# A change to a kernel

A Trainium2 kernel in raw Bass for eight cores. Each change is traced through the code before it is run; then its result is given, and at the end why.

## The inputs

From the reference program:

~~~python
D_MODEL = 1024
BATCH = 8
SEQ = 4096
DEPTH = 2
PLE_DIM = 256
N_MIXERS = 2
N_GLA_LAYERS = (DEPTH + 1) // 2
N_SWA_LAYERS = DEPTH // 2
GLA_HEADS = 4
GLA_DK = D_MODEL // 2 // GLA_HEADS
GLA_DV = D_MODEL // GLA_HEADS
GLA_LOWRANK = 16
GLA_TAU = 16.0
GLA_CHUNK = 64
GLA_IN_COLS = 2 * GLA_HEADS * GLA_DK + 2 * GLA_HEADS * GLA_DV + GLA_LOWRANK
SWA_HEAD_DIM = 64
SWA_Q_HEADS = D_MODEL // SWA_HEAD_DIM
SWA_KV_HEADS = 4
SWA_WINDOW = 128
SWA_BLOCK = 128
SWA_IN_COLS = (SWA_Q_HEADS + 2 * SWA_KV_HEADS) * SWA_HEAD_DIM
D_FF = 4 * D_MODEL
DEEPNORM_ALPHA = (2.0 * DEPTH) ** 0.25
DEEPNORM_BETA = (8.0 * DEPTH) ** -0.25
LN_EPS = 1e-5
RMS_EPS = 1e-5
kernel_name = 'hybrid_gla_swa_sink_deepnorm'
def setup_inputs(seed: int = 0) -> dict:
    key = jax.random.key(seed)
    ks = jax.random.split(key, 22)
    nrm = jax.random.normal
    f32 = jnp.float32
    D = D_MODEL
    x = nrm(ks[0], (BATCH, SEQ, D), f32)
    p = nrm(ks[1], (DEPTH, BATCH, SEQ, PLE_DIM), f32)
    gla_w_in = nrm(ks[2], (N_GLA_LAYERS, D, GLA_IN_COLS), f32) * D ** -0.5
    gla_w_gk_up = nrm(ks[3], (N_GLA_LAYERS, GLA_LOWRANK, GLA_HEADS * GLA_DK), f32) * GLA_LOWRANK ** -0.5
    gla_b_gk = 0.1 * nrm(ks[4], (N_GLA_LAYERS, GLA_HEADS * GLA_DK), f32)
    gla_norm_g = 1.0 + 0.02 * nrm(ks[5], (N_GLA_LAYERS, GLA_DV), f32)
    gla_w_out = nrm(ks[6], (N_GLA_LAYERS, GLA_HEADS * GLA_DV, D), f32) * (GLA_HEADS * GLA_DV) ** -0.5 * DEEPNORM_BETA
    swa_w_qkv = nrm(ks[7], (N_SWA_LAYERS, D, SWA_IN_COLS), f32) * D ** -0.5
    swa_b_qkv = 0.02 * nrm(ks[8], (N_SWA_LAYERS, SWA_IN_COLS), f32)
    swa_sinks = 0.5 * nrm(ks[9], (N_SWA_LAYERS, SWA_Q_HEADS), f32)
    swa_w_out = nrm(ks[10], (N_SWA_LAYERS, SWA_Q_HEADS * SWA_HEAD_DIM, D), f32) * (SWA_Q_HEADS * SWA_HEAD_DIM) ** -0.5 * DEEPNORM_BETA
    swa_b_out = 0.02 * nrm(ks[11], (N_SWA_LAYERS, D), f32)
    mlp_w_up = nrm(ks[12], (DEPTH, D, D_FF), f32) * D ** -0.5
    mlp_w_down = nrm(ks[13], (DEPTH, D_FF, D), f32) * D_FF ** -0.5 * DEEPNORM_BETA
    ln1_g = 1.0 + 0.02 * nrm(ks[14], (DEPTH, D), f32)
    ln1_b = 0.02 * nrm(ks[15], (DEPTH, D), f32)
    ln2_g = 1.0 + 0.02 * nrm(ks[16], (DEPTH, D), f32)
    ln2_b = 0.02 * nrm(ks[17], (DEPTH, D), f32)
    ple_w_proj = nrm(ks[18], (DEPTH, PLE_DIM, D), f32) * PLE_DIM ** -0.5
    ple_w_gate = nrm(ks[19], (DEPTH, D, D), f32) * D ** -0.5
    ple_b_gate = 0.02 * nrm(ks[20], (DEPTH, D), f32)
    return {'x': x, 'p': p,
            'gla_w_in': gla_w_in, 'gla_w_gk_up': gla_w_gk_up, 'gla_b_gk': gla_b_gk,
            'gla_norm_g': gla_norm_g, 'gla_w_out': gla_w_out,
            'swa_w_qkv': swa_w_qkv, 'swa_b_qkv': swa_b_qkv, 'swa_sinks': swa_sinks,
            'swa_w_out': swa_w_out, 'swa_b_out': swa_b_out,
            'mlp_w_up': mlp_w_up, 'mlp_w_down': mlp_w_down,
            'ln1_g': ln1_g, 'ln1_b': ln1_b, 'ln2_g': ln2_g, 'ln2_b': ln2_b,
            'ple_w_proj': ple_w_proj, 'ple_w_gate': ple_w_gate, 'ple_b_gate': ple_b_gate}
~~~

## The kernel

This version passes the check below. Parts that the changes do not touch are left out, as marked.

~~~python
from contextlib import ExitStack
import numpy as np
import concourse.bass as bass
import concourse.mybir as mybir
from concourse.bass_utils import run_bass_kernel_spmd
F32 = mybir.dt.float32
BF16 = mybir.dt.bfloat16
AF = mybir.ActivationFunctionType
ALU = mybir.AluOpType
ENGS = ["pe", "dve", "act", "pool", "sp"]
D = 1024
SEQ = 4096
NB = 8
G = 512
NT = G // 128
UW = 4096
ALPHA = float((2.0 * 2) ** 0.25)
LN_EPS = 1e-5
RMS_EPS = 1e-5
GLA_TAU = 16.0
# ... lines 21 to 26 stand in the diff
    count = [0]
    def __init__(self):
        self.i = None
# ... lines 30 to 38 stand in the diff
        self.writes = tuple(r.name if isinstance(r, Bank) else r for r in writes)
        self.dma_key = dma_key
# ... lines 41 to 46 stand in the diff
        self.ready = None
        self.rank = 0
        self.seq = 0
        self.token = None
        self.signal = False
        self.clock = None
        self.waits = None
        self.t0 = 0.0
        self.t1 = 0.0
class Until:
    def __init__(self, ready):
        self.ready = ready
# ... lines 59 to 65 stand in the diff
        self.ops = {e: [] for e in ENGS}
        self.last_w = {}
        self.readers = {}
        self.order = []
        self.free = {e: 0.0 for e in ENGS}
        self.dma_free = 0.0
        self.bank_free = {b: 0.0 for b in range(nbanks)}
        self.bank_users = {b: [] for b in range(nbanks)}
# ... lines 74 to 79 stand in the diff
                o.deps[id(w)] = w
            if r.startswith("ps"):
                for rd in self.readers.get(r, ()):
                    o.soft[id(rd)] = rd
        for r in o.writes:
            w = self.last_w.get(r)
            if w is not None:
                o.deps[id(w)] = w
            for rd in self.readers.get(r, ()):
                o.deps[id(rd)] = rd
        for r in o.reads:
            self.readers.setdefault(r, []).append(o)
        for r in o.writes:
            self.last_w[r] = o
# ... lines 94 to 96 left out
    def dep_time(self, o, eng):
        t = 0.0
        for ds in (o.deps, o.soft):
            for d in ds.values():
                e = d.t1 + (0.0 if d.eng == eng and d.dma_key is None else self.HOP)
# ... lines 102 to 104 left out
    def start_of(self, o):
        if o.ready is None:
            for ds in (o.deps, o.soft):
                for d in ds.values():
                    if not d.done:
                        return None
            for d in o.after:
                if not d.done:
                    return None
            o.ready = [(f, self.dep_time(o, f[0])) for f in o.forms]
        bank_t = 0.0
        if o.fill:
            if len(self.bank_free) < len(o.fill):
                return None
            bank_t = sorted(self.bank_free.values())[len(o.fill) - 1] + self.HOP
        best = None
        for f, t in o.ready:
            s = max(t, bank_t, self.free[f[0]])
            if best is None or s + f[2] < best[0]:
                best = (s + f[2], s, f)
        o.eng, o.fn, o.cost = best[2]
        return best[1]
    def commit(self, o, t0):
        for b in o.fill:
            i = min(self.bank_free, key=lambda k: (self.bank_free[k], k))
            del self.bank_free[i]
            b.i = i
            for u in self.bank_users[i]:
                o.deps[id(u)] = u
            self.bank_users[i] = []
        o.t0 = t0
        if o.dma_key is not None:
            self.free[o.eng] = t0 + 0.06
            self.dma_free = max(self.dma_free, t0) + o.cost / self.DMA_RATE
            o.t1 = self.dma_free + self.DMA_LAT
        else:
            self.free[o.eng] = t0 + o.cost
# ... lines 142 to 147 stand in the diff
                if u is not None:
                    us[id(u)] = u
            self.bank_users[b.i] = list(us.values())
        self.ops[o.eng].append(o)
        self.order.append(o)
    def op(self, eng, fn, reads=(), writes=(), cost=0.2, dma_key=None):
        o = Op([(eng, fn, cost)], reads, writes, dma_key)
        self.name(o)
        self.commit(o, self.start_of(o))
        return o
    def add(self, gen, rank, early=0.0):
        self.streams.append([rank, gen, None, [], early, False])
    def run(self):
        while True:
            moved = True
            while moved:
                moved = False
                for s in self.streams:
                    while not s[5] and len(s[3]) < self.WINDOW:
                        if s[2] is None:
# ... lines 168 to 173 left out
                        if isinstance(rq, Until):
                            if not rq.ready():
                                break
                        else:
                            self.name(rq)
                            s[3].append(rq)
# ... lines 180 to 182 left out
            for s in self.streams:
                behind = False
                for o in s[3]:
# ... lines 186 to 192 left out
                    key = (t, o.rank, s[0], o.seq)
# ... lines 194 to 202 left out
    def plan(self):
        for o in self.order:
            deps = dict(o.deps)
# ... lines 206 to 212 left out
        for o in self.order:
            if o.dma_key is not None:
                key = "d_" + str(o.dma_key)
                counts[key] = counts.get(key, 0) + 16
                o.token = (key, counts[key])
            elif o.signal:
                key = "e_" + o.eng
# ... lines 220 to 255 left out
    def emit_engine(self, eng, h, sems):
        for o in self.ops[eng]:
# ... lines 258 to 260 left out
            if o.token is not None:
                k, v = o.token
                ins.then_inc(sems[k], 16 if o.dma_key is not None else 1)
class Ring:
    def __init__(self, name, slots, units):
        self.name = name
        self.slots = slots
        self.units = units
        self.loaded = 0
        self.taken = 0
        self.used = set()
# ... lines 272 to 296 left out
L0_N = 26
L1_UNITS = dict(q=0, kv=2, wo=3, up=5, dn=13, gt=21)
L1_N = 23
UNITS = (L0_UNITS, L1_UNITS)
NU = L0_N + L1_N
# ... lines 302 to 304 left out
def prep_shared(inp):
# ... lines 306 to 321 left out
    wpj = np.stack([_tm(f(inp["ple_w_proj"][l]), 512) for l in range(2)])
# ... lines 323 to 336 left out
    for l in range(2):
        for nm in ("ln1_g", "ln1_b", "ln2_g", "ln2_b"):
            cols.append(f(inp[nm][l]).reshape(8, 128).T)
    small = np.ascontiguousarray(np.concatenate(cols, axis=1))
    assert small.shape[1] == SM_W, small.shape
    bgr = np.ascontiguousarray(f(inp["ple_b_gate"]))
    return dict(ws=ws, wpj=wpj, lnr=lnr, bor=bor, wgl=wgl, wgu=wgu, small=small, bgr=bgr)
def prep_core(x, p):
    T = x.shape[0]
    ng = T // G
    xt = np.ascontiguousarray(x.reshape(ng, G, 8, 128).transpose(0, 3, 2, 1)).reshape(ng, 128, 8 * G)
    pt = np.ascontiguousarray(p.reshape(2, ng, G, 2, 128).transpose(0, 1, 4, 3, 2)).reshape(2, ng, 128, 2 * G)
    return dict(x=np.ascontiguousarray(x), xt=xt, pt=pt)
def job_of(j):
    return (j // 4) * 2 + (j % 2), (j // 2) % 2
def build_nc(n_groups=8):
    T = n_groups * G
    NJ = 2 * n_groups
    nc = bass.Bass("TRN2", target_bir_lowering=False, dynamic_dma_scratch_size=8192)
    x_d = nc.dram_tensor("x", [T, D], F32, kind="ExternalInput").ap()
    xt_d = nc.dram_tensor("xt", [n_groups, 128, 8 * G], F32, kind="ExternalInput").ap()
    pt_d = nc.dram_tensor("pt", [2, n_groups, 128, 2 * G], F32, kind="ExternalInput").ap()
    ws_d = nc.dram_tensor("ws", [NU, 128, UW], F32, kind="ExternalInput").ap()
    wpj_d = nc.dram_tensor("wpj", [2, 128, 2048], F32, kind="ExternalInput").ap()
    lnr_d = nc.dram_tensor("lnr", [4, 128, 2 * D], F32, kind="ExternalInput").ap()
    bor_d = nc.dram_tensor("bor", [128, D], F32, kind="ExternalInput").ap()
    wgl_d = nc.dram_tensor("wgl", [128, 128], F32, kind="ExternalInput").ap()
    wgu_d = nc.dram_tensor("wgu", [16, 512], F32, kind="ExternalInput").ap()
    sm_d = nc.dram_tensor("small", [128, SM_W], F32, kind="ExternalInput").ap()
# ... lines 366 to 371 stand in the diff
    with st:
        def sb(name, shape, dt):
            return st.enter_context(nc.sbuf_tensor(name, shape, dt))
        h_tok = [sb(f"h{c}", [128, NT, D], F32) for c in range(2)]
        xT = [sb(f"xT{c}", [128, 8, G], BF16) for c in range(2)]
        hid = sb("hid", [128, 32, G], BF16)
        mring = [sb(f"mring{i}", [128, UW], BF16) for i in range(3)]
        sring = [sb(f"sring{i}", [128, UW], BF16) for i in range(3)]
        NAR = 33
        ar = sb("ar", [128, NAR * 512], BF16)
        fbuf = [sb(f"fbuf{i}", [128, G], F32) for i in range(4)]
        tmpa = [sb(f"tmpa{i}", [128, G], F32) for i in range(2)]
        lnr = sb("lnr_sb", [128, 2, D], F32)
        xnb = sb("xnb", [128, NT, D], BF16)
        S_f = sb("S_f", [128, 4, 256], F32)
        S_b = [sb(f"S_b{i}", [128, 4, 256], BF16) for i in range(2)]
        pT = sb("pT", [128, 2, G], BF16)
        wpj = sb("wpj_sb", [128, 2048], BF16)
# ... lines 390 to 397 left out
        rmask = sb("rmask", [128, G], BF16)
        nbgk = sb("nbgk", [128, 4], F32)
        esink = sb("esink", [128, 8], F32)
        mv = [sb(f"mv{c}", [128, NT, 2], F32) for c in range(2)]
        bst = [sb(f"bst{c}", [128, NT, 12], F32) for c in range(2)]
        lnv = [sb(f"lnv{c}", [128, NT], F32) for c in range(2)]
        rstd = [sb(f"rstd{c}", [128, NT], F32) for c in range(2)]
        nmr = [sb(f"nmr{c}", [128, NT], F32) for c in range(2)]
        ebl = sb("ebl", [128, 4, NT], F32)
# ... lines 407 to 413 left out
        def hn(c, t, hs=(0, 1)):
            return [f"h{c}_{t}_{hf}" for hf in hs]
        def xn(c, ts=range(NT), kcs=range(8)):
            return [f"xT{c}_{t}_{kc}" for t in ts for kc in kcs]
        qtT = [blk(hd) for hd in range(4)]
        ktT = [blk(4 + hd) for hd in range(4)]
        A_Q, A_K, A_V, A_G, A_KH, A_KHT, A_A, A_GKL, A_OG = 0, 4, 8, 16, 24, 26, 28, 30, 31
        v_tok = lambda t, hd: ar[:, (A_V + t * 2) * 512 + hd * 256:(A_V + t * 2) * 512 + (hd + 1) * 256]
        og = ar[:, A_OG * 512:(A_OG + 2) * 512]
        gkl = ar[0:16, A_GKL * 512:(A_GKL + 1) * 512]
# ... lines 424 to 431 stand in the diff
        S.op("pool", lambda h: h.dma_start(out=wgl[:].rearrange("p k j -> p (k j)"), in_=wgl_d[:, :]), writes=["wgl"], dma_key="c1", cost=1e5)
        S.op("pool", lambda h: h.dma_start(out=wub[0:16, 0:512], in_=wgu_d[:, :]), writes=["wub"], dma_key="c2", cost=1e5)
        S.op("pool", lambda h: h.dma_start(out=wub[32:33, :], in_=bgr_d[0:1, :]), writes=["wub0"], dma_key="c3", cost=1e4)
        S.op("pool", lambda h: h.dma_start(out=wub[64:65, :], in_=bgr_d[1:2, :]), writes=["wub1"], dma_key="c4", cost=1e4)
        S.op("sp", lambda h: h.dma_start(out=lnr[:, 0, :], in_=bor_d[:, :]), writes=["lnr"], dma_key="c5", cost=5e5)
        S.op("dve", lambda h: h.memset(identb[:], 1.0), writes=["identb"])
        S.op("pool", lambda h: h.affine_select(out=identb[:], in_=identb[:], pattern=[[-1, 128]], compare_op=ALU.is_equal, fill=0.0, base=0, channel_multiplier=1), reads=["identb"], writes=["identb"])
        S.op("dve", lambda h: h.memset(onesb[:], 1.0), writes=["onesb"])
        S.op("dve", lambda h: h.memset(mask2[:], 1.0), writes=["mask2"])
        S.op("pool", lambda h: h.affine_select(out=mask2[:, 0, :], in_=mask2[:, 0, :], pattern=[[-1, 128]], compare_op=ALU.is_gt, fill=0.0, base=0, channel_multiplier=1), reads=["mask2"], writes=["mask2"])
        S.op("pool", lambda h: h.affine_select(out=mask2[:, 1, :], in_=mask2[:, 1, :], pattern=[[1, 128]], compare_op=ALU.is_ge, fill=0.0, base=0, channel_multiplier=-1), reads=["mask2"], writes=["mask2"])
        S.op("dve", lambda h: h.memset(rmask[:], 1.0), writes=["rmask"])
        for t in range(NT):
            S.op("dve", lambda h, t=t: h.memset(rmask[:, t * 128:t * 128 + 1], 0.0), reads=["rmask"], writes=["rmask"])
        S.op("dve", lambda h: h.memset(S_f[:], 0.0), writes=[f"S_f{hd}" for hd in range(4)])
        S.op("dve", lambda h: h.memset(S_b[0][:], 0.0), writes=[f"S_b0_{hd}" for hd in range(4)])
        S.op("dve", lambda h: h.memset(kT[:, :, 0:128], 0.0), writes=["kTp"])
        S.op("dve", lambda h: h.memset(v_sb[:, 0, :], 0.0), writes=["v0"])
        S.op("dve", lambda h: h.tensor_scalar(out=nbgk[:], in0=small[:, SM_BGK:SM_BGK + 4], scalar1=-1.0, scalar2=None, op0=ALU.mult), reads=["small"], writes=["nbgk"])
        S.op("act", lambda h: h.activation(out=esink[:], in_=small[:, SM_SNK:SM_SNK + 8], func=AF.Exp), reads=["small"], writes=["esink"])
        S.op("act", lambda h: h.mul(out=lnr[:, 1, :], in_=lnr[:, 0, :], mul=1.0 / ALPHA), reads=["lnr"], writes=["lnr"], cost=1.1)
        S.op("sp", lambda h: h.dma_start(out=bos_d[:, :], in_=lnr[:, 1, :]), reads=["lnr"], writes=["bos"], dma_key="c6", cost=5e5)
        turns = [("pre", 0), ("pre", 1)]
        for j in range(NJ):
            turns.append(("post", j))
            if j + 2 < NJ:
                turns.append(("pre", j + 2))
        state = {"turn": 0, "lnr": 0, "lnr_used": 0, "pT": 0, "pT_used": 0, "wpj": 0, "wpj_used": 0, "up": 0}
        hid_read = [-1] * 4
        munits, sunits, lnseq = [], [], []
        for j in range(NJ):
            layer = job_of(j)[1]
            U = UNITS[layer]
            munits += [(layer, U["up"] + i) for i in range(8)] + [(layer, U["dn"] + i) for i in range(8)]
        for kind, j in turns:
            layer = job_of(j)[1]
            U = UNITS[layer]
            if kind == "post":
                sunits += [(layer, U["gt"]), (layer, U["gt"] + 1)]
                lnseq.append(2 * layer + 1)
            elif layer == 0:
                sunits += [(0, u) for u in (2, 0, 1, 3, 4, 5, 6, 7)]
                lnseq.append(0)
            else:
                sunits += [(1, u) for u in (0, 1, 2, 3, 4)]
                lnseq += [-1, 2]
# ... lines 478 to 496 stand in the diff
            return (k,) + R.slot(k)
        def lnr_loader():
            for i, e in enumerate(lnseq):
                yield Until(lambda i=i: state["lnr_used"] >= i)
                if e < 0:
                    yield O("sp", lambda h: h.dma_start(out=lnr[:, 0, :], in_=bos_d[:, :]), ["bos"], ["lnr"], 5e5, dma_key="lnr")
                else:
                    yield O("sp", lambda h, e=e: h.dma_start(out=lnr[:].rearrange("p a d -> p (a d)"), in_=lnr_d[e]), [], ["lnr"], 1e6, dma_key="lnr")
                state["lnr"] = i + 1
# ... lines 506 to 521 stand in the diff
            def f(h):
                for kc in range(8):
                    ins = h.matmul(ps[b.i][:], lhsT=wt[:, (m * 8 + kc) * 128:(m * 8 + kc + 1) * 128], rhs=xT[c][:, kc, :], start=(kc == 0), stop=(kc == 7))
                return ins
            return mmul(b, [wres] + xn(c), 1.71, f)
        def tm_op(b, wt, wres, t, c):
            def f(h):
                for kc in range(8):
                    ins = h.matmul(ps[b.i][:], lhsT=xT[c][:, kc, t * 128:(t + 1) * 128], rhs=wt[:, kc * 512:(kc + 1) * 512], start=(kc == 0), stop=(kc == 7))
                return ins
            return mmul(b, [wres] + xn(c, [t]), 1.71, f)
        def copy_op(out, in_, reads, writes, n=1.0, drop=()):
            return either([("act", lambda h: h.copy(out=out, in_=in_()), 0.6 * n), ("dve", lambda h: h.tensor_copy(out=out, in_=in_()), 0.66 * n)], reads, writes, drop)
        def ln_stats(c, t):
            for hf in range(2):
                yield O("dve", lambda h, hf=hf: h.bn_stats(out=bst[c][:, t, hf * 6:(hf + 1) * 6], in_=h_tok[c][:, t, hf * 512:(hf + 1) * 512]),
                        hn(c, t, [hf]), [f"bst{c}_{t}_{hf}"], 0.69)
            yield O("dve", lambda h: h.bn_aggr(out=mv[c][:, t, :], in_=bst[c][:, t, :]), [f"bst{c}_{t}_0", f"bst{c}_{t}_1"], [f"mv{c}_{t}"], 0.21)
# ... lines 540 to 549 stand in the diff
                for t in range(NT):
                    def f(h, t=t, bb=bb, half=half):
                        for i in range(4):
                            kc = half * 4 + i
                            ins = h.transpose(psb[bb[i // 2].i][:, (i % 2) * 512 + t * 128:(i % 2) * 512 + (t + 1) * 128], xnb[:, t, kc * 128:(kc + 1) * 128], identb[:])
                        return ins
                    yield O("pe", f, [f"xnb{t}", "identb"], bb, 0.3, fill=bb if t == 0 else ())
                for i in range(4):
# ... lines 558 to 562 left out
                    fa = lambda h, kc=kc, b=b, cs=cs, g_ap=g_ap, b_ap=b_ap: h.activation(out=xT[c][:, kc, :], in_=psb[b.i][:, cs], func=AF.Identity, scale=g_ap, bias=b_ap)
                    fv = lambda h, kc=kc, b=b, cs=cs, g_ap=g_ap, b_ap=b_ap: h.tensor_scalar(out=xT[c][:, kc, :], in0=psb[b.i][:, cs], scalar1=g_ap, scalar2=b_ap, op0=ALU.mult, op1=ALU.add)
                    yield either([("act", fa, 0.75), ("dve", fv, 0.55)], [b, "small"], xn(c, kcs=[kc]), drop=[b] if i % 2 == 1 else ())
        def ln_residual(c, i):
            yield Until(lambda: state["lnr"] > i)
            for t in range(NT):
                yield O("act", lambda h, t=t: h.activation(out=h_tok[c][:, t, :], in_=h_tok[c][:, t, :], func=AF.Identity, scale=rstd[c][:, t:t + 1], bias=nmr[c][:, t:t + 1]),
                        hn(c, t) + [f"rstd{c}_{t}", f"nmr{c}_{t}"], hn(c, t), 1.2)
                yield O("pool", lambda h, t=t: h.tensor_tensor(out=h_tok[c][:, t, :], in0=h_tok[c][:, t, :], in1=lnr[:, 0, :], op=ALU.mult), hn(c, t) + ["lnr"], hn(c, t), 2.45)
                yield O("pool", lambda h, t=t: h.tensor_tensor(out=h_tok[c][:, t, :], in0=h_tok[c][:, t, :], in1=lnr[:, 1, :], op=ALU.add), hn(c, t) + ["lnr"], hn(c, t), 2.45)
            state["lnr_used"] = i + 1
        def residual_add(c, t, half, b):
            sl = slice(half * 512, (half + 1) * 512)
            return O("dve", lambda h: h.scalar_tensor_tensor(out=h_tok[c][:, t, sl], in0=h_tok[c][:, t, sl], scalar=ALPHA, in1=ps[b.i][:], op0=ALU.mult, op1=ALU.add),
                     [b] + hn(c, t, [half]), hn(c, t, [half]), 0.68, drop=[b])
# ... lines 578 to 589 left out
        def pre0(c, g):
# ... lines 591 to 601 left out
            def chain(hd):
                X, E = fbuf[(hd % 2) * 2], fbuf[(hd % 2) * 2 + 1]
                xn, en = f"fb{(hd % 2) * 2}", f"fb{(hd % 2) * 2 + 1}"
# ... lines 605 to 619 left out
            def qk(hd, wq, wk):
                X, E = fbuf[(hd % 2) * 2], fbuf[(hd % 2) * 2 + 1]
                xn, en = f"fb{(hd % 2) * 2}", f"fb{(hd % 2) * 2 + 1}"
# ... lines 623 to 657 left out
            def stage_ab(t):
# ... lines 659 to 677 left out
                yield copy_op(blk(A_KH + pi), lambda b=b: psb[b.i][:, 0:512], [b], an(A_KH + pi), 0.8, drop=[b])
            def stage_cd(t):
# ... lines 680 to 682 left out
                sr, srn = S_b[tg % 2], f"S_b{tg % 2}_"
                sw, swn = S_b[(tg + 1) % 2], f"S_b{(tg + 1) % 2}_"
                bo = []
                for half in range(2):
                    b = Bank()
                    bo.append(b)
                    def f(h, b=b, half=half):
                        for q_ in range(2):
                            hd = half * 2 + q_
                            cs = slice(q_ * 256, q_ * 256 + 256)
# ... lines 693 to 695 left out
                    yield mmul(b, an(A_Q + half * 2, 2) + [f"{srn}{half * 2}", f"{srn}{half * 2 + 1}"] + an(A_A + pi) + an(A_V + 2 * t + half), 0.45, f, after=gates)
                for half in range(2):
                    b = Bank()
                    def f(h, b=b, half=half):
                        for q_ in range(2):
                            hd = half * 2 + q_
                            ins = h.matmul(ps[b.i][:, q_ * 256:(q_ + 1) * 256], lhsT=blk(A_KH + pi)[:, hd * 128:(hd + 1) * 128], rhs=v_tok(t, hd), start=True, stop=True)
                        return ins
                    yield mmul(b, an(A_KH + pi) + an(A_V + 2 * t + half), 0.25, f)
                    for q_ in range(2):
                        hd = half * 2 + q_
                        yield O("dve", lambda h, b=b, hd=hd, q_=q_: h.scalar_tensor_tensor(out=sw[:, hd, :], in0=S_f[:, hd, :], scalar=ebl[:, hd, t:t + 1], in1=ps[b.i][:, q_ * 256:(q_ + 1) * 256], op0=ALU.mult, op1=ALU.add),
                                [b, f"ebl{hd}", f"S_f{hd}"], [f"{swn}{hd}"], 0.48)
# ... lines 709 to 715 stand in the diff
                    yield O("act", lambda h, b=b, cs=cs, hd=hd: h.activation(out=blk(A_GKL)[:, 0:256], in_=ps[b.i][:, cs], func=AF.Square, accum_out=ssq[:, hd:hd + 1]), [b], an(A_GKL) + [f"ssq{hd}"], 0.58)
                yield O("act", lambda h: h.activation(out=lns[:], in_=ssq[:], func=AF.Ln, bias=RMS_EPS, scale=1.0 / 256.0), [f"ssq{hd}" for hd in range(4)], ["lns"], 0.2)
                yield O("act", lambda h: h.activation(out=rinv[:], in_=lns[:], func=AF.Exp, scale=-0.5, bias=HALF_LN), ["lns"], ["rinv"], 0.2)
                return bo
            def stage_og(t, bo):
                ts = slice(t * 128, (t + 1) * 128)
                for hd in range(4):
                    b = bo[hd // 2]
                    cs = slice((hd % 2) * 256, (hd % 2) * 256 + 256)
                    yield O("dve", lambda h, b=b, cs=cs, hd=hd: h.scalar_tensor_tensor(out=og[:, hd * 256:(hd + 1) * 256], in0=ps[b.i][:, cs], scalar=rinv[:, hd:hd + 1],
                                                                                        in1=ar[:, (A_G + 2 * t) * 512 + hd * 256:(A_G + 2 * t) * 512 + (hd + 1) * 256], op0=ALU.mult, op1=ALU.mult),
                                [b, "rinv"] + an(A_G + 2 * t + hd // 2), an(A_OG + hd // 2, 1, [hd % 2 * 2, hd % 2 * 2 + 1]), 0.48, drop=[b] if hd % 2 == 1 else ())
# ... lines 728 to 732 left out
                yield mmul(b, an(A_OG, 2) + ["identb"], 0.5, f)
                yield copy_op(xT[c][:, :, ts], lambda b=b: psb[b.i][:, 0:1024].rearrange("p (k i) -> p k i", k=8), [b], xn(c, [t]), 1.6, drop=[b])
            w2 = []
            yield from stage_ab(0)
            for t in range(NT):
                bo = yield from stage_cd(t)
                if t + 1 < NT:
                    yield from stage_ab(t + 1)
# ... lines 741 to 746 stand in the diff
            yield from wo_tile(c, NT - 1, w2)
            yield from ln_norm(c, NT - 1)
            yield from ln_transpose(c, SM_LNC)
            yield from ln_residual(c, li)
        def pre1(c, g):
            li = lnctr[0]
            lnctr[0] += 2
            U = L1_UNITS
            yield Until(lambda: state["lnr"] > li)
            for t in range(NT):
                yield O("pool", lambda h, t=t: h.tensor_tensor(out=h_tok[c][:, t, :], in0=h_tok[c][:, t, :], in1=lnr[:, 0, :], op=ALU.add), hn(c, t) + ["lnr"], hn(c, t), 2.45)
            state["lnr_used"] = li + 1
            for uq in range(2):
                k, wt, wres = yield from want(RS, 1, U["q"] + uq)
                for m in range(4):
# ... lines 762 to 764 left out
                    yield O("dve", lambda h, b=b, cc=cc: h.tensor_scalar(out=blk(cc), in0=ps[b.i][:], scalar1=small[:, SM_BQ + cc:SM_BQ + cc + 1], scalar2=0.125, op0=ALU.add, op1=ALU.mult),
                                [b, "small"], an(cc), 0.75, drop=[b])
                RS.used.add(k)
            k, wt, wres = yield from want(RS, 1, U["kv"])
            for m in range(2):
                b = Bank()
                yield fm_op(b, wt, wres, m, c)
                yield O("act", lambda h, b=b, m=m: h.activation(out=kT[:, m, 128:128 + G], in_=ps[b.i][:], func=AF.Identity, bias=small[:, SM_BK + m:SM_BK + m + 1], scale=1.0),
                            [b, "small"], [f"kT{m}"], 0.69, drop=[b])
            for t in range(NT):
                b = Bank()
                def f(h, b=b, t=t, wt=wt):
                    for kc in range(8):
                        ins = h.matmul(ps[b.i][:, 0:256], lhsT=xT[c][:, kc, t * 128:(t + 1) * 128], rhs=wt[:, 2048 + kc * 256:2048 + (kc + 1) * 256], start=(kc == 0), stop=(kc == 7))
# ... lines 779 to 832 left out
            for u in range(NUN + 1):
# ... lines 834 to 837 left out
                if u == 2:
                    for half in range(2):
                        w2.append((yield from want(RS, 1, U["wo"] + half)))
                if u >= 4 and u % 2 == 0:
                    yield from wo_tile(c, u // 2 - 2, w2)
            yield O("pool", lambda h: h.tensor_copy(out=kT[:, :, 0:128], in_=kT[:, :, G:G + 128]), ["kT0", "kT1"], ["kTp", "kT0", "kT1"], 0.5)
# ... lines 844 to 848 left out
        def mlp(c, j, layer):
            U = UNITS[layer]
            yield Until(lambda: state["up"] == j)
            ups = []
            for u in range(8):
                k, wt, wres = yield from want(RM, layer, U["up"] + u)
                for m in range(4):
                    mi = u * 4 + m
                    if m == 0 and u % 2 == 0:
                        yield Until(lambda u=u: hid_read[u // 2] >= j - 1)
                    b = Bank()
                    o = fm_op(b, wt, wres, m, c)
                    o.rank = MLP
# ... lines 862 to 870 stand in the diff
                for uu in range(4):
                    k, wt, wres = yield from want(RM, layer, U["dn"] + half * 4 + uu)
                    if half == 1 and uu == 3:
                        state["up"] = j + 1
                    for t in range(NT):
                        def f(h, b=banks[t], uu=uu, t=t, wt=wt):
                            for kc in range(8):
                                kk = uu * 8 + kc
                                ins = h.matmul(ps[b.i][:], lhsT=hid[:, kk, t * 128:(t + 1) * 128], rhs=wt[:, kc * 512:(kc + 1) * 512], start=(kk == 0), stop=(kk == 31))
                            return ins
                        o = O("pe", f, [wres] + [f"hid{uu * 8 + kc}" for kc in range(8)], [banks[t]], 1.71, fill=[banks[t]] if uu == 0 else (), after=ups if uu == 0 else ())
                        o.rank = MLP
                        yield o
                    RM.used.add(k)
# ... lines 885 to 890 left out
        def post(c, j, g, layer):
            li = lnctr[0]
            lnctr[0] += 1
            U = UNITS[layer]
            for t in range(NT):
                yield from ln_norm(c, t)
            yield from ln_transpose(c, SM_LNC + layer * 32 + 16)
            yield from ln_residual(c, li)
            w2 = []
            for half in range(2):
                w2.append((yield from want(RS, layer, U["gt"] + half)))
            yield Until(lambda: state["pT"] > j)
            br = 32 * (layer + 1)
            for t in range(NT):
                for half in range(2):
# ... lines 906 to 910 left out
                    def f(h, b=b, wt=wt, half=half, t=t):
                        for kc in range(8):
                            h.matmul(ps[b.i][:], lhsT=xT[c][:, kc, t * 128:(t + 1) * 128], rhs=wt[:, kc * 512:(kc + 1) * 512], start=(kc == 0), stop=False)
                        return h.matmul(ps[b.i][:], lhsT=onesb[br:br + 1, :], rhs=wub[br:br + 1, half * 512:(half + 1) * 512], start=False, stop=True)
                    yield mmul(b, [wres, "onesb", f"wub{layer}"] + xn(c, [t]), 1.95, f)
                    yield O("act", lambda h, b=b, sg=sg: h.activation(out=sg[:], in_=ps[b.i][:], func=AF.Tanh, scale=0.5), [b], [sn], 0.6, drop=[b])
                    b = Bank()
                    def f2(h, b=b, half=half, t=t):
                        for k2 in range(2):
                            ins = h.matmul(ps[b.i][:], lhsT=pT[:, k2, t * 128:(t + 1) * 128], rhs=wpj[:, (half * 2 + k2) * 512:(half * 2 + k2 + 1) * 512], start=(k2 == 0), stop=(k2 == 1))
                        return ins
                    yield mmul(b, ["wpj", "pT"], 0.45, f2)
                    yield O("dve", lambda h, b=b, sg=sg: h.scalar_tensor_tensor(out=sg[:], in0=sg[:], scalar=1.0, in1=ps[b.i][:], op0=ALU.add, op1=ALU.mult), [sn, b], [sn], 0.68, drop=[b])
                    yield O("dve", lambda h, sg=sg, t=t, hs=hs: h.scalar_tensor_tensor(out=h_tok[c][:, t, hs], in0=sg[:], scalar=0.5, in1=h_tok[c][:, t, hs], op0=ALU.mult, op1=ALU.add), [sn] + hn(c, t, [half]), hn(c, t, [half]), 0.9)
                if t == NT - 1:
                    for k, wt, wres in w2:
                        RS.used.add(k)
                    state["pT_used"] = j + 1
                if layer == 0:
                    yield copy_op(xnb[:, t, :], lambda t=t: h_tok[c][:, t, :], hn(c, t), [f"xnb{t}"], 1.4)
                    b = Bank()
                    def f3(h, b=b, t=t):
                        for kc in range(8):
                            ins = h.transpose(psb[b.i][:, kc * 128:(kc + 1) * 128], xnb[:, t, kc * 128:(kc + 1) * 128], identb[:])
                        return ins
                    yield mmul(b, [f"xnb{t}", "identb"], 0.5, f3)
                    yield copy_op(xT[c][:, :, t * 128:(t + 1) * 128], lambda b=b: psb[b.i][:, 0:1024].rearrange("p (k i) -> p k i", k=8), [b], xn(c, [t]), 1.6, drop=[b])
                else:
                    yield O("sp", lambda h, t=t: h.dma_start(out=y_d[g * G + t * 128:g * G + (t + 1) * 128, :], in_=h_tok[c][:, t, :]), hn(c, t), [f"y{c}_{t}"], 5e5, dma_key=f"y{c}_{t}")
        def my_turn(kind, j):
# ... lines 941 to 948 stand in the diff
                yield from (pre0(c, g) if layer == 0 else pre1(c, g))
                state["turn"] += 1
                yield from mlp(c, j, layer)
                yield from my_turn("post", j)
                yield from post(c, j, g, layer)
                if layer == 1 and j + 2 < NJ:
                    gn, _ = job_of(j + 2)
                    yield from load_x(c, gn)
# ... lines 957 to 968 stand in the diff
        sems = {k: st.enter_context(nc.semaphore(k)) for k in keys}
        with nc.Block() as block:
            @block.tensor
            def _(h):
                S.emit_engine("pe", h, sems)
            @block.vector
            def _(h):
                S.emit_engine("dve", h, sems)
            @block.scalar
            def _(h):
                S.emit_engine("act", h, sems)
            @block.gpsimd
            def _(h):
                S.emit_engine("pool", h, sems)
            @block.sync
            def _(h):
                S.emit_engine("sp", h, sems)
    return nc
def kernel(**inputs):
# ... lines 988 to 990 left out
    nc = build_nc(SEQ // G)
    in_maps = []
    for c in range(NB):
        m = dict(shared)
        m.update(prep_core(x[c], p[:, c]))
        in_maps.append(m)
    res = run_bass_kernel_spmd(nc, in_maps, core_ids=list(range(NB)))
    return np.stack([r["y"] for r in res.results], axis=0).astype(np.float32)
~~~

## The check

Each version is built for the chip and then run in the instruction-level simulator with its race detector on. The run must end, and the outputs must be finite and agree with the reference within bounds. A version can fail by a data race, a semaphore race, a deadlock, NaN or inf, wrong values, a read of memory that it has not written, or a refusal by the build. The simulator fills memory that was never written with NaN and refuses most reads of bytes that still belong to an earlier tile.

## Change 1, to the kernel above

~~~diff
--- before.py
+++ after.py
@@ -21,6 +21,7 @@
 HALF_LN = -0.6931471805599453
 QSCALE = float(128 ** -0.5)
 MLP = 1
+CAST = 2.4e6
 INF = 1e30
 class Bank:
     __slots__ = ("i", "name")
@@ -30,9 +31,9 @@
         Bank.count[0] += 1
         self.name = f"ps#{Bank.count[0]}"
 class Op:
-    __slots__ = ("forms", "eng", "fn", "cost", "reads", "writes", "dma_key", "fill", "drop", "after", "deps", "soft", "done",
+    __slots__ = ("forms", "eng", "fn", "cost", "reads", "writes", "dma_key", "fill", "drop", "after", "also", "deps", "soft", "done",
                  "ready", "rank", "seq", "token", "signal", "clock", "waits", "t0", "t1")
-    def __init__(self, forms, reads, writes, dma_key=None, fill=(), drop=(), after=()):
+    def __init__(self, forms, reads, writes, dma_key=None, fill=(), drop=(), after=(), also=()):
         self.forms = forms
         self.eng, self.fn, self.cost = forms[0]
         self.reads = tuple(r.name if isinstance(r, Bank) else r for r in reads)
@@ -41,6 +42,7 @@
         self.fill = tuple(fill)
         self.drop = tuple(drop)
         self.after = tuple(after)
+        self.also = tuple(also)
         self.deps = {}
         self.soft = {}
         self.done = False
@@ -59,7 +61,7 @@
 class Sched:
     HOP = 0.10
     DMA_LAT = 2.0
-    DMA_RATE = 190e3
+    DMA_RATE = 350e3
     WINDOW = 120
     SPARE = 4
     def __init__(self, nbanks=8):
@@ -74,6 +76,8 @@
         self.streams = []
         self.seq = 0
     def name(self, o):
+        for d in o.also:
+            o.deps[id(d)] = d
         for r in o.reads:
             w = self.last_w.get(r)
             if w is not None:
@@ -142,6 +146,7 @@
             o.t1 = t0 + o.cost + (0.2 if o.eng == "pe" else 0.05)
         o.done = True
         for b in o.drop:
+            assert b.i not in self.bank_free
             self.bank_free[b.i] = o.t1
             us = {}
             for u in [self.last_w.get(b.name)] + self.readers.get(b.name, []):
@@ -366,6 +371,7 @@
     bgr_d = nc.dram_tensor("bgr", [2, D], F32, kind="ExternalInput").ap()
     y_d = nc.dram_tensor("y", [T, D], F32, kind="ExternalOutput").ap()
     wsb_d = nc.dram_tensor("wsb", [NU, 128, UW], BF16).ap()
+    xtb_d = nc.dram_tensor("xtb", [n_groups, 128, 8 * G], BF16).ap()
     bos_d = nc.dram_tensor("bos", [128, D], F32).ap()
     S = Sched()
     st = ExitStack()
@@ -424,8 +430,8 @@
         A_PT = 8
         ps = [st.enter_context(nc.psum_tensor(f"ps{i}", [128, 512], F32)) for i in range(8)]
         psb = [p_[:].bitcast(BF16) for p_ in ps]
-        def O(eng, fn, reads, writes, cost, dma_key=None, fill=(), drop=(), after=()):
-            return Op([(eng, fn, cost)], reads, writes, dma_key, fill, drop, after)
+        def O(eng, fn, reads, writes, cost, dma_key=None, fill=(), drop=(), after=(), also=()):
+            return Op([(eng, fn, cost)], reads, writes, dma_key, fill, drop, after, also)
         def either(forms, reads, writes, drop=()):
             return Op(forms, reads, writes, drop=drop)
         S.op("sp", lambda h: h.dma_start(out=small[:], in_=sm_d[:, :]), writes=["small"], dma_key="c0", cost=3e5)
@@ -478,19 +484,42 @@
         RM = Ring("mring", mring, munits)
         RS = Ring("sring", sring, sunits)
         cast_done = set()
+        loads = {"mring": [], "sring": []}
+        bg = [L0_N + L1_UNITS["up"] + i for i in range(16)]
         def loader(R):
+            mine = loads[R.name]
             for k, (layer, u) in enumerate(R.units):
                 yield Until(lambda k=k: R.may_load(k))
                 buf, res = R.slot(k)
                 uid = u + (L0_N if layer else 0)
+                also = []
+                if R is RM and k < 3:
+                    yield Until(lambda: len(loads["sring"]) > 3)
+                    also = [loads["sring"][3]]
+                if uid in bg:
+                    cast_done.add(uid)
+                    yield Until(lambda uid=uid: f"wsb{uid}" in S.last_w)
                 if uid not in cast_done:
                     cast_done.add(uid)
-                    yield O("pool", lambda h, buf=buf, uid=uid: h.dma_start(out=buf[:], in_=ws_d[uid]), [], [res], 2.0e6, dma_key="c" + res)
+                    o = O("pool", lambda h, buf=buf, uid=uid: h.dma_start(out=buf[:], in_=ws_d[uid]), [], [res], CAST, dma_key="c" + res, also=also)
+                    mine.append(o)
+                    yield o
                     R.loaded = k + 1
-                    yield O("sp", lambda h, buf=buf, uid=uid: h.dma_start(out=wsb_d[uid], in_=buf[:]), [res], [f"wsb{uid}"], 1.0e6, dma_key="b" + res)
+                    yield O("sp", lambda h, buf=buf, uid=uid: h.dma_start(out=wsb_d[uid], in_=buf[:]), [res], [f"wsb{uid}"], 1.05e6, dma_key="b" + res)
                 else:
-                    yield O("sp", lambda h, buf=buf, uid=uid: h.dma_start(out=buf[:], in_=wsb_d[uid]), [f"wsb{uid}"], [res], 1.05e6, dma_key="l" + res)
+                    o = O("sp", lambda h, buf=buf, uid=uid: h.dma_start(out=buf[:], in_=wsb_d[uid]), [f"wsb{uid}"], [res], 1.05e6, dma_key="l" + res)
+                    mine.append(o)
+                    yield o
                     R.loaded = k + 1
+        def caster():
+            todo = [(16 + (3 * i) // 2, i % 2, f"wsb{uid}", wsb_d[uid], ws_d[uid]) for i, uid in enumerate(bg)]
+            for j in range(2, NJ):
+                g, layer = job_of(j)
+                if layer == 0:
+                    todo.append((16 * (j - 2) - 10, 2 + g % 2, f"xtb{g}", xtb_d[g], xt_d[g]))
+            for at, key, name, dst, src in sorted(todo, key=lambda e: e[0]):
+                yield Until(lambda at=at: len(loads["mring"]) > at)
+                yield O("pool", lambda h, dst=dst, src=src: h.dma_start(out=dst, in_=src), [], [name], CAST, dma_key=f"x{key}", also=[loads["mring"][at]])
         def want(R, layer, u):
             k = R.take(layer, u)
             yield Until(lambda: R.loaded > k)
@@ -506,16 +535,26 @@
         def p_loader():
             for j in range(NJ):
                 g, layer = job_of(j)
-                yield Until(lambda j=j: state["pT_used"] >= j)
+                yield Until(lambda j=j: state["pT_used"] >= j and len(loads["sring"]) > 5)
+                late = loads["sring"][5:6] if j == 0 else ()
                 if j % 2 == 0:
-                    yield O("pool", lambda h, layer=layer: h.dma_start(out=wpj[:], in_=wpj_d[layer]), [], ["wpj"], 1e6, dma_key="wpj")
-                yield O("pool", lambda h, layer=layer, g=g: h.dma_start(out=pT[:].rearrange("p k t -> p (k t)"), in_=pt_d[layer, g]), [], ["pT"], 5e5, dma_key="pT")
+                    yield O("pool", lambda h, layer=layer: h.dma_start(out=wpj[:], in_=wpj_d[layer]), [], ["wpj"], 1e6, dma_key="wpj", also=late)
+                yield O("pool", lambda h, layer=layer, g=g: h.dma_start(out=pT[:].rearrange("p k t -> p (k t)"), in_=pt_d[layer, g]), [], ["pT"], 5e5, dma_key="pT", also=late)
                 state["pT"] = j + 1
         def load_x(c, g):
-            yield O("pool", lambda h: h.dma_start(out=xT[c][:].rearrange("p k t -> p (k t)"), in_=xt_d[g]), [], xn(c), 2e6, dma_key=f"xT{c}")
+            if g < 2:
+                yield O("pool", lambda h: h.dma_start(out=xT[c][:].rearrange("p k t -> p (k t)"), in_=xt_d[g]), [], xn(c), CAST, dma_key=f"xT{c}", also=loads["sring"][1:2] if g else ())
+            else:
+                yield O("sp", lambda h: h.dma_start(out=xT[c][:].rearrange("p k t -> p (k t)"), in_=xtb_d[g]), [f"xtb{g}"], xn(c), 1.05e6, dma_key=f"xT{c}")
         def load_h(c, g):
+            late = ()
+            if g < 2:
+                yield Until(lambda: len(loads["sring"]) > 4 + 2 * g)
+                late = loads["sring"][4 + 2 * g:5 + 2 * g]
             for t in range(NT):
-                yield O("sp", lambda h, t=t: h.dma_start(out=h_tok[c][:, t, :], in_=x_d[g * G + t * 128:g * G + (t + 1) * 128, :]), [], hn(c, t), 5e5, dma_key=f"h{c}_{t}")
+                yield O("sp", lambda h, t=t: h.dma_start(out=h_tok[c][:, t, :], in_=x_d[g * G + t * 128:g * G + (t + 1) * 128, :]), [], hn(c, t), 5e5, dma_key=f"h{c}_{t}", also=late)
+            h_named.add(g)
+        h_named = set()
         def mmul(b, reads, n, f, after=()):
             return O("pe", f, reads, [b], n, fill=[b], after=after)
         def fm_op(b, wt, wres, m, c):
@@ -540,10 +579,11 @@
             yield O("act", lambda h: h.activation(out=lnv[c][:, t:t + 1], in_=mv[c][:, t, 1:2], func=AF.Ln, bias=LN_EPS, scale=1.0), [f"mv{c}_{t}"], [f"lnv{c}_{t}"], 0.2)
             yield O("act", lambda h: h.activation(out=rstd[c][:, t:t + 1], in_=lnv[c][:, t:t + 1], func=AF.Exp, scale=-0.5), [f"lnv{c}_{t}"], [f"rstd{c}_{t}"], 0.2)
         def ln_norm(c, t):
-            yield O("dve", lambda h: h.tensor_scalar(out=xnb[:, t, :], in0=h_tok[c][:, t, :], scalar1=mv[c][:, t, 0:1], scalar2=rstd[c][:, t:t + 1], op0=ALU.subtract, op1=ALU.mult),
-                    hn(c, t) + [f"mv{c}_{t}", f"rstd{c}_{t}"], [f"xnb{t}"], 0.8)
             yield O("dve", lambda h: h.tensor_scalar(out=nmr[c][:, t:t + 1], in0=mv[c][:, t, 0:1], scalar1=rstd[c][:, t:t + 1], scalar2=-1.0, op0=ALU.mult, op1=ALU.mult),
                     [f"mv{c}_{t}", f"rstd{c}_{t}"], [f"nmr{c}_{t}"], 0.2)
+            fv = lambda h: h.tensor_scalar(out=xnb[:, t, :], in0=h_tok[c][:, t, :], scalar1=mv[c][:, t, 0:1], scalar2=rstd[c][:, t:t + 1], op0=ALU.subtract, op1=ALU.mult)
+            fa = lambda h: h.activation(out=xnb[:, t, :], in_=h_tok[c][:, t, :], func=AF.Identity, scale=rstd[c][:, t:t + 1], bias=nmr[c][:, t:t + 1])
+            yield either([("dve", fv, 1.0), ("act", fa, 1.23)], hn(c, t) + [f"mv{c}_{t}", f"rstd{c}_{t}", f"nmr{c}_{t}"], [f"xnb{t}"])
         def ln_transpose(c, col):
             for half in range(2):
                 bb = [Bank(), Bank()]
@@ -709,7 +749,7 @@
                     for q_ in range(2):
                         hd = half * 2 + q_
                         yield O("dve", lambda h, b=b, hd=hd, q_=q_: h.scalar_tensor_tensor(out=S_f[:, hd, :], in0=S_f[:, hd, :], scalar=ebl[:, hd, t:t + 1], in1=ps[b.i][:, q_ * 256:(q_ + 1) * 256], op0=ALU.mult, op1=ALU.add),
-                                    [b, f"ebl{hd}", f"S_f{hd}"], [f"S_f{hd}"], 0.48, drop=[b])
+                                    [b, f"ebl{hd}", f"S_f{hd}"], [f"S_f{hd}"], 0.48, drop=[b] if q_ else ())
                 for hd in range(4):
                     b = bo[hd // 2]
                     cs = slice((hd % 2) * 256, (hd % 2) * 256 + 256)
@@ -741,6 +781,7 @@
                 if t == 1:
                     for half in range(2):
                         w2.append((yield from want(RS, 0, U["wo"] + half)))
+                    yield Until(lambda: g in h_named)
                 yield from stage_og(t, bo)
                 if t > 0:
                     yield from wo_tile(c, t - 1, w2)
@@ -862,9 +903,10 @@
                     ups.append(o)
                     yield o
                     i = mi % len(tmpa)
-                    yield O("act", lambda h, b=b, i=i: h.activation(out=tmpa[i][:], in_=ps[b.i][:], func=AF.Relu), [b], [f"tmpa{i}"], 0.6, drop=[b])
-                    fq = lambda h, i=i, mi=mi: h.tensor_tensor(out=hid[:, mi, :], in0=tmpa[i][:], in1=tmpa[i][:], op=ALU.mult)
-                    yield either([("dve", fq, 0.88), ("pool", fq, 1.04)], [f"tmpa{i}"], [f"hid{mi}"])
+                    yield O("act", lambda h, b=b, i=i: h.activation(out=tmpa[i][:], in_=ps[b.i][:], func=AF.Relu), [b], [f"tmpa{i}"], 0.6)
+                    fs = lambda h, i=i, mi=mi: h.activation(out=hid[:, mi, :], in_=tmpa[i][:], func=AF.Square)
+                    fq = lambda h, b=b, i=i, mi=mi: h.tensor_tensor(out=hid[:, mi, :], in0=tmpa[i][:], in1=ps[b.i][:], op=ALU.mult)
+                    yield either([("act", fs, 0.63), ("dve", fq, 0.69)], [f"tmpa{i}", b], [f"hid{mi}"], drop=[b])
                 RM.used.add(k)
             for half in range(2):
                 banks = [Bank() for t in range(NT)]
@@ -941,8 +983,9 @@
             yield Until(lambda: turns[state["turn"]] == (kind, j))
         def chain_stream(c):
             g0, _ = job_of(c)
+            if c:
+                yield Until(lambda: len(loads["sring"]) > 2)
             yield from load_x(c, g0)
-            yield from load_h(c, g0)
             for j in range(c, NJ, 2):
                 g, layer = job_of(j)
                 yield from my_turn("pre", j)
@@ -957,12 +1000,15 @@
                     yield from load_h(c, gn)
                 state["turn"] += 1
         turns.append(None)
-        S.add(loader(RM), 0)
+        S.add(chain_stream(0), 0)
         S.add(loader(RS), 1)
-        S.add(lnr_loader(), 2)
-        S.add(p_loader(), 3)
-        S.add(chain_stream(0), 4)
-        S.add(chain_stream(1), 5)
+        S.add(chain_stream(1), 2)
+        S.add(loader(RM), 3)
+        S.add(lnr_loader(), 4)
+        S.add(p_loader(), 5)
+        S.add(caster(), 6)
+        S.add(load_h(0, 0), 7)
+        S.add(load_h(1, 1), 8)
         S.run()
         S.op("sp", lambda h: None, reads=[f"y{c}_{t}" for c in range(2) for t in range(NT)])
         keys = S.plan()
~~~

### Trace

1. Hunks in order.
 - `CAST = 2.4e6` and `DMA_RATE = 350e3`: scheduler costs only.
 - `Op` gains `also`; `name` copies it into `deps`.
 - `commit` asserts that a dropped bank is not already free.
 - New DRAM `xtb` [n_groups,128,4096] BF16.
 - `loader` records its loads, delays mring k<3, and leaves 16 layer-1 MLP units to `caster`.
 - `caster` casts DRAM to DRAM on pool, keys x0..x3.
 - `p_loader`, `load_x` and `load_h` gain gates; `load_x` for g>=2 reads `xtb` on sp.
 - `ln_norm` writes `nmr` first and may run on act.
 - S_f updates drop the bank once.
 - `pre0` waits for `h_named`.
 - The MLP square reads PSUM on dve or tmpa on act.
 - Streams are reordered; the first `load_h` calls become streams.

2. Does `also` create a cycle? `mine.append(o)` precedes `yield o`, and `run` names a yielded op at once. `start_of` returns None until every dep is done, so commit order is a topological order. Engine queues follow that order, so instruction waits cannot cycle. What remains is a stall of the scheduler, inside its `Until` calls or for want of free banks.

3. Do the startup gates stall? mring 0..2 need sring load 3 named; that needs sring slot 0 used, which chain 0 provides without mring. `load_h(0,0)` needs five sring loads, `load_h(1,1)` seven, `p_loader` six. Layer 0 has eight pre units in a three-slot ring: load 4 follows use of 1, load 6 follows use of 3. The wo units are wanted at t == 1, after the earlier projections. `yield Until(lambda: g in h_named)` needs only sring 4 (g=0) or 6 (g=1) named. `h_named.add(g)` runs after the fourth h load is named, so later readers find `last_w`. The printed h users in `pre0`, `wo_tile` after it, `ln_norm` and `ln_residual`, come later. No stall shows.

4. Caster arithmetic. Jobs 0 and 1 are layer 0, jobs 2 and 3 layer 1, so mring loads 32..47 are bg[0..15] in order (up 5..12, dn 13..20). Cast i is gated by mring load 16+(3*i)//2: i=0 at 16, i=1 at 17, i=2 at 19, i=10 at 31, i=15 at 38, while its consumer is load 32+i, at most 47. The gate always precedes the consumer, so no circular wait. The loader's `Until(... in S.last_w)` guarantees that the `wsb` dependency exists. No sring unit lies in bg (uids 31..46): RS uses L1 units 0..4 and 21..22.

5. xtb: could a load be named before its cast? g=2 (j=4) casts at 22, g=3 at 38, g=4 (j=8) at 86. `load_x(0,2)` is named after job 2, whose MLP wanted mring 47; `load_x(0,4)` comes after job 6, past load 111. The caster stream gets its turn in every naming sweep, so `xtb{g}` has a writer and sp waits on it. The f32-to-bf16 cast is issued from pool, which the Trainium skill requires for casts; the sp read is bf16 to bf16.

6. PSUM in the MLP. `fq` has one PSUM input and one SBUF input: relu(x)*x equals relu(x)^2. `fs` squares tmpa. Both list `b` as a read, and the drop moves to that op. The act Relu reader is a soft dependency, so it is committed first and enters `bank_users`. The bank stays held throughout.

7. S_f drop: with `drop=[b] if q_ else ()`, can q_=1 commit before q_=0 and release the bank early? `name` puts every earlier reader of a "ps" name into `o.soft`, and `start_of` demands soft deps done. q_=0 therefore commits first, and the new assert holds here. `stage_og` and `ln_transpose` also drop once per bank.

8. `ln_norm`: `nmr` is written, then named in the reads of the xnb op. The act form uses the same scale and bias operands as `ln_residual`: rstd*h - mean*rstd. Values match.

9. Semaphores. `plan` gives each DMA `counts[key] + 16` in commit order. Ring keys serialise themselves: a slot's next load follows its readers, which waited on the earlier load. `y{c}_{t}` is its own written name, giving a WAW. `xT{c}` now serves pool, then sp, ordered by WAW on `xn(c)`. The gating waits on mring keys see later increments only after the awaited load has finished.

10. Are two casts on x0 ordered the same way? Cast 0 writes `wsb31` with value 16; cast 2 writes `wsb33` with value 32; cast 4 has 48. Their reads are `[]` and their names differ, so there is no RAW, WAR or WAW between them. The only extra dependency of cast 2 is mring load 19, and that load waits for the users of load 16, not for cast 0. The first consumer of cast 0 is mring load 32. Cast 2 can thus be issued while cast 0 is in flight.

11. Does pool queue order rescue it? The Trainium skill states that nothing orders DMAs across the 16 engines, and that two in-flight DMAs sharing one semaphore let a wait pass before the earlier one has landed. Load 32 waits x0 >= 16 while casts 2 to 10 may already be issued. Spacing of about three units of matmul makes overlap unlikely in time, but is not an ordering.

12. Could an unseen line chain equal keys? The bodies of `plan` and the tail of `name` are partly left out. The printed `Sched` fields include no per-key record, and the printed token code only counts. x2 and x3 do close: cast g=4 waits on mring 86, whose slot was freed by matmuls that depended on the xT load of `xtb2`. x0 and x1 have no such path.

13. Weighing: naming, bank lifetimes, operands and values close on quoted lines. The open fault is the x0/x1 reuse with unordered casts, a wait that different increments can meet. It stands on every schedule as a missing ordering, with no competing earlier fault. The forecast is a semaphore race, tempered by the unseen planning lines.

Verdict before the run: it fails with a semaphore race (chance of passing: 39 in 100).

### Result

The version failed with a semaphore race.

~~~text
SemaphoreRace: SP (I-29630) waits for semaphore $137 d_x1 >= 32, which can be met by Pool (I-28548) (incremented it to 32) and also by Pool (I-28588) (incremented it to 96): on hardware the wait may pass after either.
~~~

## Trying a fix

Steps 10 and 11 found it. In the message, 32 on `d_x1` is cast 3, awaited by mring load 35 on SP; 96 is cast 11, gated only by load 32. Separate keys for the 16 weight casts close it without making Pool wait for earlier casts.

~~~diff
--- before.py
+++ after.py
@@ -513,9 +513,9 @@
                     R.loaded = k + 1
         def caster():
-            todo = [(16 + (3 * i) // 2, i % 2, f"wsb{uid}", wsb_d[uid], ws_d[uid]) for i, uid in enumerate(bg)]
+            todo = [(16 + (3 * i) // 2, i, f"wsb{uid}", wsb_d[uid], ws_d[uid]) for i, uid in enumerate(bg)]
             for j in range(2, NJ):
                 g, layer = job_of(j)
                 if layer == 0:
-                    todo.append((16 * (j - 2) - 10, 2 + g % 2, f"xtb{g}", xtb_d[g], xt_d[g]))
+                    todo.append((16 * (j - 2) - 10, len(bg) + g % 2, f"xtb{g}", xtb_d[g], xt_d[g]))
             for at, key, name, dst, src in sorted(todo, key=lambda e: e[0]):
                 yield Until(lambda at=at: len(loads["mring"]) > at)
~~~

Keys x0 to x15 each count one cast, so a wait for 16 has one possible source. The xtb casts move to x16 and x17, where each later cast follows matmuls that used the earlier xtb. Fourteen semaphores are added to roughly 56 visible keys. Ring, h, y and xT keys remain ordered by their buffers. The main risk is a second fault hidden by the early stop. Chance of passing: 86 in 100.

The patched version stopped with an error in the simulator.

~~~text
RuntimeError: Attempt to update semaphore #154 d_xT0 but it's being used by a software dma
~~~

### A second try, on top of the first

The run got past the `d_x1` race; the first patch held for it, and a second fault that the race had hidden now shows. The message says that `d_xT0` is updated while a software DMA uses it. In `load_x`, the branch for `g < 2` issues from pool with key `xT{c}`, and the new branch for later groups issues from sp with the same key. So `d_xT0` is counted first by the load of group 0 through software descriptors and then by the load of group 2 through hardware ones. Change 1 set this off by adding the sp branch; step 9 looked only at the order. The repair gives the sp loads their own semaphore. `xT1` has the same slip and is mended by the same line. No other printed key is shared between pool and sp: ring keys differ by their prefixes `c`, `b` and `l`.

~~~diff
--- before.py
+++ after.py
@@ -546,5 +546,5 @@
                 yield O("pool", lambda h: h.dma_start(out=xT[c][:].rearrange("p k t -> p (k t)"), in_=xt_d[g]), [], xn(c), CAST, dma_key=f"xT{c}", also=loads["sring"][1:2] if g else ())
             else:
-                yield O("sp", lambda h: h.dma_start(out=xT[c][:].rearrange("p k t -> p (k t)"), in_=xtb_d[g]), [f"xtb{g}"], xn(c), 1.05e6, dma_key=f"xT{c}")
+                yield O("sp", lambda h: h.dma_start(out=xT[c][:].rearrange("p k t -> p (k t)"), in_=xtb_d[g]), [f"xtb{g}"], xn(c), 1.05e6, dma_key=f"xb{c}")
         def load_h(c, g):
             late = ()
~~~

Each of `xT0` and `xT1` now counts only its one pool load, and `xb0` and `xb1` count only sp loads. Successive sp loads on one key write the same `xn(c)` names, so each follows the readers of the one before, and its waits have one source. Two more semaphores fit. The remaining risk is a fault later in the run, such as values in the MLP or in the `xtb` path, which earlier stops hid. Chance of passing: 87 in 100.

The patched version passed the check.

The run confirms that neither shared-key fault remains and that the change's casts, gates and `xtb` path pass together; the patched version was not run on a chip. It cures both faults: 16 weight casts count on 16 keys, and the SP loads of `xT` on keys apart from Pool's. No overlap is given up, only 16 more semaphores are used in all. That load 35 waits for cast 3 rests on left-out lines and is likely.

## Why change 1 failed

The deciding rule is in the first message, that the wait may pass after either of two increments, and in the Trainium skill's page on DMA: each of 16 engines adds 1 as it finishes, so two in-flight DMAs sharing a semaphore can fill each other's count. It advises one semaphore per in-flight slot. Before the change each weight cast wrote a ring slot, and the slot's next load waited for its readers. After it, cast 11 is ordered only after load 32, and so neither after load 35's wait nor after the increments of cast 3 that the wait counts.

The second fault has its own rule, given by the second message: a semaphore that a software DMA uses may not be updated from elsewhere. Order by the buffer does not lift it. Before the change every load of `xT{c}` was issued from Pool.

By that DMA page a chip could be harmed by the first fault: load 35 could start before `wsb34` has landed. No chip run shows how often.

The trace in hindsight. The forecast was right for the first fault, and step 10 decided it, with the rule from step 11. Its example is `d_x0`; the message shows the same fault on `d_x1`. Recounted and right: gates 16, 17, 19, 31 and 38, `xtb` gates 22, 38 and 86, `bg` uids 31 to 46, mring loads 32 to 47. Step 12 left open whether an unseen line chains equal keys; the result settles that none protects `d_x1`. Its closure of x2 and x3 agrees with the patched version, which still shares one key between even and one between odd `xtb` casts and passes. Step 9 rightly found the loads on `xT{c}` ordered, but did not ask whether pool and sp may count on one semaphore. That second fault showed only after the first was gone.

To carry over. When a change spreads independent DMAs over a few semaphore keys by a modulus, check for each key that the next DMA is ordered after the wait for the one before, or after the increments which that wait counts, by a dependency and not by time or issue order. When it moves a DMA from pool to sp, check also that no semaphore is left with both kinds.
